# A change to a kernel

A Trainium2 kernel in raw Bass. Each change is traced through the code before it is run; then its result is given, and at the end why.

## The inputs

From the reference program:

~~~python
D_MODEL = 1024
BATCH = 1
SEQ = 1024
DEPTH = 1
DEC_BATCH = 8
DEC_SEQ = 1
PAST_LEN = 1024
PAGE_SIZE = 128
H_A = 4
DK_A = 32
DV_A = 64
GATE_RANK = 16
GATE_TAU = 16.0
GLA_CHUNK = 64
H_D = 12
DH_D = 64
DIL_CONFIGS = ((128, 1), (512, 4), (2048, 16))
MAX_WINDOW = 2048
N_BUCKETS = 32
MAX_DISTANCE = 2048
N_EXPERTS = 16
N_EXPERT_GROUPS = 4
TOP_K = 2
D_FF_EXPERT = 512
EPS = 1e-6
MIX_WIDTH = H_A * DV_A + H_D * DH_D
PROJ_SIZES = (H_A * DK_A, H_A * DK_A, H_A * DV_A, GATE_RANK, H_A * DV_A, H_D * DH_D, H_D * DH_D, H_D * DH_D)
D_IN = sum(PROJ_SIZES)
kernel_name = "hymba_gla_dilated_moe_step"
_drawn_inputs = setup_inputs
def setup_inputs(seed: int = 0) -> dict:
    key = jax.random.key(seed)
    ks = jax.random.split(key, 32)
    f32 = jnp.float32
    win = min(MAX_WINDOW, PAST_LEN)
    def nrm(k, shape, s):
        return jax.random.normal(k, shape, f32) * s
    return {
        "x_prompt": nrm(ks[0], (BATCH, SEQ, D_MODEL), 1.0),
        "x_sample": nrm(ks[1], (DEC_BATCH, DEC_SEQ, D_MODEL), 1.0),
        "state_gla": nrm(ks[2], (DEPTH, DEC_BATCH, H_A, DK_A, DV_A), 1.0),
        "cache_win_k": nrm(ks[3], (DEPTH, DEC_BATCH, win, H_D, DH_D), 1.0),
        "cache_win_v": nrm(ks[4], (DEPTH, DEC_BATCH, win, H_D, DH_D), 1.0),
        "c_prompt": nrm(ks[5], (BATCH, D_MODEL), 1.0),
        "c_sample": nrm(ks[6], (DEC_BATCH, D_MODEL), 1.0),
        "w_ada": nrm(ks[7], (DEPTH, D_MODEL, 6 * D_MODEL), 0.3 * D_MODEL ** -0.5),
        "b_ada": nrm(ks[8], (DEPTH, 6 * D_MODEL), 0.02),
        "norm1_g": 1.0 + nrm(ks[9], (DEPTH, D_MODEL), 0.02),
        "norm2_g": 1.0 + nrm(ks[10], (DEPTH, D_MODEL), 0.02),
        "w_in": nrm(ks[11], (DEPTH, D_MODEL, D_IN), D_MODEL ** -0.5),
        "w_gate_up": nrm(ks[12], (DEPTH, GATE_RANK, H_A * DK_A), GATE_RANK ** -0.5),
        "b_gate": nrm(ks[13], (DEPTH, H_A * DK_A), 0.1),
        "gla_norm_g": 1.0 + nrm(ks[14], (DEPTH, H_A * DV_A), 0.02),
        "w_o": nrm(ks[15], (DEPTH, MIX_WIDTH, D_MODEL), MIX_WIDTH ** -0.5),
        "rel_bias": nrm(ks[16], (N_BUCKETS, H_D), 0.5),
        "router_w": nrm(ks[17], (D_MODEL, N_EXPERTS), D_MODEL ** -0.5),
        "router_b": nrm(ks[18], (N_EXPERTS,), 0.01),
        "moe_w_gate": nrm(ks[19], (DEPTH, N_EXPERTS, D_MODEL, D_FF_EXPERT), D_MODEL ** -0.5),
        "moe_w_up": nrm(ks[20], (DEPTH, N_EXPERTS, D_MODEL, D_FF_EXPERT), D_MODEL ** -0.5),
        "moe_w_down": nrm(ks[21], (DEPTH, N_EXPERTS, D_FF_EXPERT, D_MODEL), D_FF_EXPERT ** -0.5),
        "final_norm_g": 1.0 + nrm(ks[22], (D_MODEL,), 0.02),
    }
def setup_inputs(seed=0):
    import zlib
    import numpy as np
    out = dict(_drawn_inputs(seed))
    spreads = {}
    factors = {'cache_win_k': 3.79,
     'cache_win_v': 3.056,
     'gla_norm_g': 38.232,
     'rel_bias': 3.68,
     'final_norm_g': 7.814,
     'norm2_g': 4.261}
    for name, (base, spread) in spreads.items():
        noise = np.random.default_rng([zlib.crc32(name.encode()), seed]).standard_normal(out[name].shape)
        drawn = base * np.exp(spread * noise) if base else spread * noise
        out[name] = __import__('jax').numpy.asarray(drawn.astype(out[name].dtype))
    for name, factor in factors.items():
        out[name] = (out[name] * factor).astype(out[name].dtype)
    return out
~~~

## The kernel

This version passes the check below. Parts that the changes do not touch are left out, as marked.

~~~python
import concourse.bass as bass
from concourse import mybir
from contextlib import ExitStack
F32 = mybir.dt.float32
F16 = mybir.dt.float16
I32 = mybir.dt.int32
U32 = mybir.dt.uint32
ALU = mybir.AluOpType
ACT = mybir.ActivationFunctionType
AX_X = mybir.AxisListType.X
P = 128
D = 1024
KC = D // P
S = 1024
NB = 8
PT = S // P
NT = PT + 1
TOK = S + NB
HA, DK, DV = 4, 32, 64
RANK = 16
HD, DH = 12, 64
PAIRS = HD // 2
GW = 2 * HA * DK + 2 * HA * DV + RANK
QW = HD * DH
NE, NG, PG = 16, 4, 4
FF = 512
MT = 2 * TOK // P + NE
# ... lines 28 to 36 left out
WS = 1024.0
# ... lines 38 to 51 left out
A_F = A_G2 + D
A_HT = A_F
A_X1 = A_F
A_MIX = A_F + NT * D
A_T = A_MIX + KC * TOK
ARENA = 53120
A_MOE = A_MIX
A_STAGE = ARENA - 3 * PIECE
class Steps:
    def __init__(self, eng, sem):
        self.eng, self.sem, self.n, self.at, self.turn, self.per = eng, sem, 0, 0, None, 0
    def value(self):
        return self.n if self.turn is None else self.turn * self.per + self.n
    def done(self, ins, wait=True):
# ... lines 66 to 69 left out
    def enter(self, turn, per):
        self.turn, self.per, self.at = turn, per, self.n
    def leave(self, turns):
        assert self.n - self.at == self.per, (self.n - self.at, self.per)
        self.turn = None
        self.n = self.at + turns * self.per
def build(nc, x_prompt, x_sample, state_gla, cache_win_k, cache_win_v, c_prompt, c_sample, w_ada, b_ada, norm1_g,
# ... lines 77 to 84 left out
    w_in_v = w_in.rearrange("l (k p) n -> p (l k) n", p=P)
# ... lines 86 to 96 left out
    h2_rows = nc.dram_tensor("h2_rows", [TOK, D], F32, kind="Internal").ap()
    slot_token = nc.dram_tensor("slot_token", [SLOTS + 2 * P, 1], U32, kind="Internal").ap()
    slot_rows = nc.dram_tensor("slot_rows", [SLOTS, D], F32, kind="Internal").ap()
    with ExitStack() as ctx:
# ... lines 101 to 103 left out
        banks = ctx.enter_context(nc.psum_tensor("banks", [P, 8 * 512], F32))
# ... lines 105 to 107 left out
        def V(off, cols, rows=P):
            return arena[0:rows, off:off + cols]
# ... lines 110 to 112 left out
        def bank(b, cols=512, rows=P, n=1):
            return banks[0:rows, 512 * b:512 * b + cols]
        _s = [A_SMALL]
        def small(cols):
            _s[0] += cols
            assert _s[0] <= A_MOD
# ... lines 119 to 144 left out
        hTh = V(A_HT, KC * TOK // 2).bitcast(F16).rearrange("p (k n) -> p k n", k=KC)
        hTl = V(A_HT + KC * TOK // 2, KC * TOK // 2).bitcast(F16).rearrange("p (k n) -> p k n", k=KC)
        mixT = V(A_MIX, KC * TOK).rearrange("p (k n) -> p k n", k=KC)
        def modrow(i, rows=33):
            return mod[0:rows, i * D:(i + 1) * D]
        def rows_of(t):
            return P if t < PT else NB
        crow = V(A_T, D, 33)
        csig = V(A_T + D, D, 33)
        wa = [V(A_T + 2 * D + s * 4096, 4096).rearrange("p (k n) -> p k n", k=KC) for s in range(3)]
        ba = [V(A_T + 2 * D + 3 * 4096 + s * 512, 512, 33) for s in range(3)]
        nrm = V(A_T + 2 * D + 3 * 4096 + 1536, 2 * D, 33)
        o_x = A_T + 2 * D + 3 * 4096 + 1536 + 2 * D
        xt = [V(o_x + s * D, D) for s in range(2)]
        bias_rows = V(A_MIX, GN, HD)
        bcA1, bcS1, sqj = V(A_MIX + 2 * D, D), V(A_MIX + 3 * D, D), V(A_MIX + 4 * D, D)
        wGh = V(A_T, KC * GW // 2).bitcast(F16).rearrange("p (k n) -> p k n", k=KC)
# ... lines 162 to 168 stand in the diff
        k2T, q4T = V(g0 + 6 * D, D), V(g0 + 7 * D, D)
        attS = [V(g0 + 8 * D + s * 512, 512) for s in range(2)]
        state = [V(g0 + 9 * D + s * 256, 256) for s in range(2)]
        dstate = V(g0 + 9 * D + 512, 256)
        g1 = g0 + 9 * D + 768
        o_sc3 = g1
        sS = V(A_CONST + _cols["oh"][0], NB * DV).rearrange("p (b v) -> p b v", b=NB)
        sc3 = V(o_sc3, 3 * NB)
        eblast = V(g1 + 24, PT)
        assert g1 + 32 <= ARENA, (g1, ARENA)
        oG = V(A_T, NT * 256).rearrange("p (t n) -> p t n", t=NT)
        tG = V(A_T + NT * 256, NT * 256).rearrange("p (t n) -> p t n", t=NT)
        blkq = [V(A_T + 2 * NT * 256 + s * 512, 512) for s in range(2)]
# ... lines 182 to 198 stand in the diff
        assert a0 <= ARENA
        zeros = V(ARENA - 512, 512)
        assert a0 <= ARENA - 512
        sqk = V(A_MOD, 2 * QW, NB).rearrange("p (g n) -> p g n", g=2)
        sqv = V(A_G2, QW, NB)
        o_sa = A_T
# ... lines 205 to 208 left out
        assert o_sb2 + 3072 + 1536 <= ARENA
# ... lines 210 to 212 left out
        selfp = V(o_sc + 1216, QW, NB)
# ... lines 214 to 219 left out
        a1 = A_T
# ... lines 221 to 227 left out
        assert a1 <= A_STAGE, (a1, A_STAGE, A_T, A_MOD, A_SMALL, _s)
# ... lines 229 to 234 left out
        sco, sel, msel, tA, tB, one1, one2, both = (R(RE) for _ in range(8))
# ... lines 236 to 247 left out
        for s in range(2):
            for parts in (w_hi, w_lo):
                parts.append([V(m0 + i * PIECE, PIECE).bitcast(F16) for i in range(2)])
# ... lines 251 to 255 left out
        assert m0 + 3 * FF <= A_STAGE
        o_used = A_CONST + _cols["cum_mid"][0]
        assert o_used + PIECE <= A_CONST + _cols["seq8"][0]
        stage = [V(A_STAGE + r * PIECE, PIECE) for r in range(3)] + [V(o_used, PIECE)]
        xg = V(A_MOD, D)
        xgTh = V(A_MOD + D, D // 2).bitcast(F16).rearrange("p (k n) -> p k n", k=KC)
        xgTl = V(A_MOD + D + D // 2, D // 2).bitcast(F16).rearrange("p (k n) -> p k n", k=KC)
# ... lines 263 to 270 left out
        csT_ok = sem("csT_ok"); ada_in = [sem(f"ada_in{s}") for s in range(3)]; ada_ps = sem("ada_ps")
# ... lines 272 to 276 left out
        wG_in = sem("wG_in"); gproj_ps = sem("gproj_ps"); gprojA = sem("gprojA"); gprojB = sem("gprojB")
# ... lines 278 to 285 left out
        wP_in = sem("wP_in"); strip_in = [sem(f"strip_in{h}") for h in range(2)]; pair_dve = sem("pair_dve"); pair_act = sem("pair_act")
        qkv_ps = sem("qkv_ps"); qkv_ok = sem("qkv_ok"); kv_out = sem("kv_out"); sq_ok = sem("sq_ok")
        qkT_ps = sem("qkT_ps"); qT_ok = sem("qT_ok"); kT_ok = sem("kT_ok"); s_ps = sem("s_ps"); s_read = sem("s_read")
        m_ok = sem("m_ok"); p_ok = sem("p_ok"); pt_ps = sem("pt_ps"); pt0_ok = sem("pt0_ok"); pt1_ok = sem("pt1_ok")
        o_ps = sem("o_ps"); o_ok = sem("o_ok"); oT_ps = sem("oT_ps"); whi_ok = sem("whi_ok"); wlo_ok = sem("wlo_ok"); v_ok = sem("v_ok")
# ... lines 291 to 317 left out
        def _(sp):
# ... lines 319 to 323 left out
            def load_ada(j, s):
                sp.dma_start(wa[s], w_ada_v[:, :, bass.ds(j * 512, 512)]).then_inc(ada_in[s], 16)
                sp.dma_start(ba[s], b_ada[0:1, bass.ds(j * 512, 512)].partition_broadcast(33)).then_inc(ada_in[s], 16)
# ... lines 327 to 336 left out
                for s in range(3):
                    sp.wait_ge(ada_added, i * 3 + (s + 1))
                    sp.nop(nofuse=True)
                    load_ada(i * 3 + (s + 3), s)
            for t in range(NT):
# ... lines 342 to 353 stand in the diff
            sp.wait_ge(snew_ok, 5)
# ... lines 355 to 365 stand in the diff
                  .then_inc(strip_in[hh], 16)
            def pair_dmas(c, last, more):
                sp.wait_ge(qkv_ok, c * NT + NT)
                sp.nop(nofuse=True)
                sp.dma_start(kp_v[:, :, bass.ds(c * P, P)], qkv[:, 0:PT, 128:256]).then_inc(kv_out, 16)
                sp.dma_start(vp_v[:, :, bass.ds(c * P, P)], qkv[:, 0:PT, 256:384]).then_inc(kv_out, 16)
                if last:
                    return
                sp.wait_ge(s_read, c * 16 + 8)
# ... lines 375 to 391 stand in the diff
                             zeros.unsqueeze(1).broadcast_to([P, MT - NE, 512])).then_inc(rows_zero, 16)
            with sp.Fori(0, PAIRS - 2) as c:
                pair_dmas(c, False, True)
            pair_dmas(PAIRS - 2, False, False)
            pair_dmas(PAIRS - 1, True, False)
# ... lines 397 to 414 left out
            def load_piece(e, p):
                src = (wg_flat, wu_flat)[p // 2][bass.ds(e * D + (p % 2) * (D // 2), D // 2), :]
                sp.dma_start(stage[p].rearrange("p (k n) -> p k n", n=FF), src.rearrange("(k p) n -> p k n", p=P))\
                  .then_inc(piece_in[p], 16)
            def load_down(e, s):
                sp.dma_start(wD[s].rearrange("p (k n) -> p k n", n=D),
                             wd_flat[bass.ds(e * FF, FF), :].rearrange("(k p) n -> p k n", p=P)).then_inc(down_in[s], 16)
            sp.dma_start(wO, w_o_v).then_inc(wO_in, 16)
            sp.dma_start(rw, router_w.rearrange("(k p) n -> p k n", p=P)).then_inc(wO_in, 16)
            for t in range(NT):
                if t >= 2:
                    sp.wait_ge(res_ok, t - 1)
                sp.dma_start(xr[t % 2][0:rows_of(t)], xp[t * P:(t + 1) * P] if t < PT else xs).then_inc(x_in[t % 2], 16)
# ... lines 428 to 431 left out
            sp.dma_start(h2_rows[S:TOK], h2[PT % 2][0:NB]).then_inc(h2_out[PT % 2], 16)
# ... lines 433 to 444 left out
            def load_expert(e, s, wait):
# ... lines 446 to 449 left out
                if wait:
                    done = sp.value_load(etab[0:1, bass.ds(e - 1, 1)], min_val=1, max_val=MT)
# ... lines 452 to 460 left out
            for t in range(NT):
                sp.wait_ge(norm_ok, 2 * NT + t + 1)
                sp.dma_start(yp[t * P:(t + 1) * P] if t < PT else ys, yA[t % YS][0:rows_of(t)]).then_inc(y_out[t % YS], 16)
# ... lines 464 to 466 left out
        def _(pool):
# ... lines 468 to 478 left out
            def keep_values(c):
                pool.wait_ge(oT_ps, c + 1)
                pool.wait_ge(qkv_ok, c * NT + NT)
                pool.nop(nofuse=True)
                nc.gpsimd.tensor_copy(vcur, qkv[:, 0:PT, 256:384]).then_inc(v_ok, 1)
# ... lines 484 to 495 left out
            for t in range(NT):
                n = rows_of(t)
                for j in range(2):
                    nc.gpsimd.indirect_dma_start(
                        slot_token, bass.IndirectOffsetOnAxis(ap=ids[0:n, 2 * t + j:2 * t + j + 1], axis=0),
# ... lines 501 to 504 left out
            def gather(t):
                pool.wait_ge(xgT_ps, t + 1)
                pool.nop(nofuse=True)
                nc.gpsimd.indirect_dma_start(
                    xg, None, h2_rows, bass.IndirectOffsetOnAxis(ap=gidx[:], axis=0)).then_inc(xg_in, 16)
# ... lines 510 to 512 left out
            def load_ids(t):
                pool.dma_start(gidx[:], slot_token[bass.ds(t * P, P), :]).then_inc(gi_in, 16)
                pool.wait_ge(gi_in, t * 16 + 16)
                pool.nop(nofuse=True)
            def expert(e):
                start = pool.value_load(etab[0:1, bass.ds(e, 1)], min_val=0, max_val=MT - 1)
                end = pool.value_load(etab[0:1, bass.ds(e + 1, 1)], min_val=1, max_val=MT)
# ... lines 520 to 531 left out
            for t in range(NT):
                n = rows_of(t)
                if t >= YS:
                    pool.wait_ge(y_out[t % YS], 16 * (t // YS))
                for j, dst in ((0, yA), (1, yB)):
                    nc.gpsimd.indirect_dma_start(
                        dst[t % YS][0:n], None, slot_rows,
                        bass.IndirectOffsetOnAxis(ap=ids[0:n, 2 * t + j:2 * t + j + 1], axis=0)).then_inc(ya_in[t % YS], 16)
        @block.scalar
        def _(act):
# ... lines 542 to 546 left out
            A(csig, crow, ACT.Exp, scale=-1.0).then_inc(neg_exp_c, 1)
            act.wait_ge(csT_ps, 1)
            A(csT.rearrange("p k m -> p (k m)"), bank(7, KC * 33), ACT.Copy).then_inc(csT_ok, 1)
            for t in range(NT):
                n = rows_of(t)
                act.wait_ge(x_in[t % 2], 16 * (t // 2 + 1))
                lk.done(A(sqj[0:n], xt[t % 2][0:n], ACT.Square, accum_out=ss[0:n, t:t + 1]))
                A(rs[0:n, t:t + 1], ss[0:n, t:t + 1], ACT.Sqrt, scale=1.0 / D, bias=eps[0:n]).then_inc(rms_ok, 1)
                if t >= 1:
                    act.wait_ge(hT_ps, t)
                    b = 2 * ((t - 1) % 2)
                    A(hTh[:, :, (t - 1) * P:t * P], banks[:, 512 * b:512 * b + 1024].rearrange("p (k n) -> p k n", k=KC),
# ... lines 559 to 571 stand in the diff
            lk.done(A(sT1, bank(2, P, NB), ACT.Abs))
            lk.done(A(T1, T1, ACT.Exp, scale=-1.0))
            lk.done(A(sT1, sT1, ACT.Exp, scale=-1.0))
            lk.done(A(T1, T1, ACT.Ln, bias=C("one")))
            A(sT1, sT1, ACT.Ln, bias=C("one", NB)).then_inc(lnz_ok, 1)
            act.wait_ge(cum_ps, 1)
            ed = Steps(act, edec_ok)
            ed.done(A(E[0], banks[:, 0:D], ACT.Exp), wait=False)
            ed.done(A(E[1], banks[:, 0:D], ACT.Exp, scale=-1.0), wait=False)
            ed.done(A(E[2], banks[:, 1024:1024 + D], ACT.Exp), wait=False)
            ed.done(A(E[3], banks[:, 2048:2048 + D], ACT.Exp), wait=False)
            ed.done(A(eblast, bank(6, PT), ACT.Exp), wait=False)
            ed.done(A(sA, sL, ACT.Exp), wait=False)
            act.wait_ge(gT_ps, 1)
            A(k2T, banks[:, 0:D], ACT.Copy).then_inc(k2T_ok, 1)
            for t in range(PT):
                act.wait_ge(att_ps, t + 1)
# ... lines 589 to 596 stand in the diff
            act.wait_ge(og_cp, NT)
            lk.done(A(tG.rearrange("p t n -> p (t n)"), oG.rearrange("p t n -> p (t n)"), ACT.Square))
            nc.scalar.sem_inc(osq_ok, 1)
            act.wait_ge(ossq_ok, 1)
            A(rs, ss, ACT.Sqrt, scale=1.0 / DV, bias=eps).then_inc(ostd_ok, 1)
            A(tG, proj[:, :, 528:784], ACT.Exp, scale=-1.0).then_inc(rexp_ok, 1)
            act.wait_ge(ogT_ps, 1)
            for c in range(2):
                lk.done(A(mixT[:, c, 0:S], banks[:, 1024 * c:1024 * c + D], ACT.Copy), wait=False)
                lk.done(A(mixT[:, c, S:TOK], bank(4 + c, NB), ACT.Copy), wait=False)
            stage_end(act, 1)
# ... lines 608 to 619 stand in the diff
            def attend(c, last):
                act.wait_ge(qkv_ok, c * NT + NT)
                qs_ = qkv[0:NB, PT].rearrange("p (g n) -> p g n", g=3)
                A(sqk[:, :, bass.ds(c * P, P)], qs_[:, 0:2], ACT.Copy).then_inc(sq_ok, 1)
                A(sqv[:, bass.ds(c * P, P)], qs_[:, 2], ACT.Copy).then_inc(sq_ok, 1)
                def exp_tile(a):
# ... lines 626 to 632 left out
                for a in range(16):
# ... lines 634 to 639 left out
                    A(pTB[a % 2][:, 0:n], bank(4, n), ACT.Copy).then_inc(pt0_ok, 1)
                    if not last:
                        if a < 2:
                            split_high(c + 1, a)
                        if a in STEP_PROJ and 1 in STEP_PROJ[a][1]:
                            t = STEP_PROJ[a][0]
                            if t == 0:
                                act.wait_ge(v_ok, c + 1)
                                act.wait_ge(sq_ok, c * 2 + 2)
                                act.wait_ge(kv_out, c * 32 + 48)
                            store_qkv(c + 1, t, 7)
                if not last:
                    store_kT(c + 1)
# ... lines 653 to 662 stand in the diff
            attend(PAIRS - 1, True)
            stage_end(act, 2)
            act.wait_ge(smax_ok, 1)
            A(srow, srow, ACT.Exp, bias=V(o_stat + 1, 1, NB * HD), accum_out=V(o_stat + 2, 1, NB * HD)).then_inc(sexp_ok, 1)
            act.wait_ge(spT_ps, 1)
            lk.done(A(spT.rearrange("p c n -> p (c n)"), bank(6, 192), ACT.Copy), wait=False)
            A(pselfT, bank(7, NB * HD, NB), ACT.Copy).then_inc(spT_ok, 1)
            stage_end(act, 3)
            for t in range(NT):
                n = rows_of(t)
                act.wait_ge(res_ok, t + 1)
                lk.done(A(sqj2[0:n], X1[0:n, t], ACT.Square, accum_out=ss[0:n, t:t + 1]))
                A(rs[0:n, t:t + 1], ss[0:n, t:t + 1], ACT.Sqrt, scale=1.0 / D, bias=eps[0:n]).then_inc(rms_ok, 1)
# ... lines 676 to 679 left out
                A(h2T[:, :, 0:w], banks[:, 2048:2048 + KC * w].rearrange("p (k n) -> p k n", k=KC), ACT.Copy).then_inc(h2T_ok, 1)
            act.wait_ge(lr_ps, NT)
            A(sco[:, 0:PT * NE], bank(6, PT * NE), ACT.Exp, scale=-1.0).then_inc(rexp2, 1)
            act.wait_ge(cleared, 7)
            A(sco[0:NB, PT * NE:RE], bank(7, NE, NB), ACT.Exp, scale=-1.0).then_inc(rexp2, 1)
            def split_piece(e, s, p):
                act.wait_ge(piece_in[p], e * 16 + 16)
                A(w_hi[s][p // 2][:, (p % 2) * PIECE:(p % 2 + 1) * PIECE], stage[p], ACT.Copy, scale=WS).then_inc(phi_ok, 1)
# ... lines 688 to 690 left out
            split_piece(0, 0, 3)
            nc.scalar.sem_inc(y_cp, 1)
            nc.scalar.sem_inc(yrow_out, 16)
            act.wait_ge(route_ok, 1)
            def high_rows(t):
                act.wait_ge(xgT_ps, t + 2)
# ... lines 697 to 703 stand in the diff
                gl.done(A(sg, bank(2), ACT.Abs, scale=1.0 / WS))
                gl.done(A(sg, sg, ACT.Exp, scale=-1.0))
                A(sg, sg, ACT.Ln, bias=C("one")).then_inc(gln_ok, 1)
                act.wait_ge(gsub_ok, t + 1)
                A(sg, sg, ACT.Exp).then_inc(gexp_ok, 1)
# ... lines 709 to 714 stand in the diff
                act.wait_ge(yrow_out, t * 16 + 16)
                A(yM, banks[:, 512 * 5:512 * 7], ACT.Copy).then_inc(y_cp, 1)
                act.wait_ge(y_cp, t + 2)
                act.dma_start(slot_rows[bass.ds(t * P, P), :], yM).then_inc(yrow_out, 16)
            def expert(e, s, last):
                start = act.value_load(etab[0:1, bass.ds(e, 1)], min_val=0, max_val=MT - 1)
                end = act.value_load(etab[0:1, bass.ds(e + 1, 1)], min_val=1, max_val=MT)
# ... lines 722 to 734 left out
            for t in range(NT + 1):
                if t < NT:
                    n = rows_of(t)
                    act.wait_ge(ya_in[t % YS], 32 * (t // YS + 1))
                    ya = yA[t % YS][0:n]
                    A(ya, ya, ACT.Copy, scale=w12[0:n, 2 * t:2 * t + 1]).then_inc(ya_sc, 1)
# ... lines 741 to 743 left out
                n = rows_of(u)
                act.wait_ge(res_ok, NT + t)
                lk.done(A(sqj3[0:n], X1[0:n, u], ACT.Square, accum_out=ss[0:n, u:u + 1]))
                A(rs[0:n, u:u + 1], ss[0:n, u:u + 1], ACT.Sqrt, scale=1.0 / D, bias=eps[0:n]).then_inc(rms_ok, 1)
        @block.vector
        def _(dve):
# ... lines 750 to 754 left out
            cl.done(v.memset(V(A_HT, TOK, 32), 0.0), wait=False)
# ... lines 756 to 768 left out
            with dve.Fori(0, 4) as i:
                ad.enter(i, 3)
                for s in range(3):
                    dve.wait_ge(ada_ps, i * 3 + (s + 1))
                    ad.done(v.tensor_tensor(mod[:, bass.ds(i * 1536 + s * 512, 512)], bank(4 + s, 512, 33), ba[s], ALU.add), wait=False)
# ... lines 774 to 779 left out
            def low_hT(t):
                n, b = rows_of(t), 2 * (t % 2)
                dve.wait_ge(hT_hi, t + 1)
                v.tensor_tensor(hTl[:, :, t * P:t * P + n], banks[:, 512 * b:512 * b + KC * n].rearrange("p (k n) -> p k n", k=KC),
                                hTh[:, :, t * P:t * P + n], ALU.subtract).then_inc(hT_ok, 1)
            for t in range(NT):
                n = rows_of(t)
# ... lines 787 to 789 left out
                if t == 0:
                    dve.wait_ge(bc_ok, 2)
                ga, sh = (bcA1, bcS1) if t < PT else (modrow(SC1, NB), modrow(SH1, NB))
                lk.done(v.scalar_tensor_tensor(out=x, in0=x, scalar=rs[0:n, t:t + 1], in1=ga, op0=ALU.mult, op1=ALU.mult))
                v.tensor_tensor(x, x, sh, ALU.add).then_inc(norm_ok, 1)
                if t >= 1:
# ... lines 796 to 807 stand in the diff
                v.tensor_scalar(proj[0:n, t, 512:GW], bank(5 + 2 * (t % 2), GW - 512, n), 1.0 / WS, None, ALU.mult).then_inc(gprojB, 1)
            lk.done(v.memset(blkq[0], 0.0), wait=False)
            lk.done(v.memset(blkq[1], 0.0), wait=False)
            lk.done(v.memset(qz, 0.0), wait=False)
            cl.done(v.memset(oG[:, PT], 0.0), wait=False)
            dve.wait_ge(gl_ps, 1)
            dve.wait_ge(dve_link, lk.n)
            lk.done(v.tensor_copy(glT[0:RANK, 0:S], banks[0:RANK, 0:S]), wait=False)
            v.tensor_copy(glT[0:RANK, S:TOK], bank(2, NB, RANK)).then_inc(gl_ok, 1)
            dve.wait_ge(gl_ok, 1)
            dve.wait_ge(dve_link, lk.n)
            nc.vector.sem_inc(gl_ok, 1)
            dve.wait_ge(lnz_ok, 1)
            lk.done(v.tensor_scalar(L, banks[:, 0:D], 0.0, 1.0 / 16, ALU.min, ALU.mult), wait=False)
            lk.done(v.tensor_scalar(sL, bank(2, P, NB), 0.0, 1.0 / 16, ALU.min, ALU.mult))
# ... lines 823 to 828 stand in the diff
            for n_, (e, src, is_q) in enumerate(((0, qv, 1), (1, kv, 0), (2, kv, 0), (3, qv, 1))):
                dve.wait_ge(edec_ok, e + 1)
                if is_q:
                    so.done(v.scalar_tensor_tensor(out=E3[e], in0=src, scalar=DK ** -0.5, in1=E3[e], op0=ALU.mult, op1=ALU.mult), wait=False)
                else:
# ... lines 834 to 853 left out
            dve.wait_ge(sc3_ps, 1)
            v.tensor_copy(sc3, bank(0, 3 * NB)).then_inc(sc3_ok, 1)
            dve.wait_ge(sc3_ok, 1)
            lk.done(v.tensor_tensor(kz, proj[0:NB, PT, P:2 * P].unsqueeze(1).broadcast_to([NB, NB, P]),
                                    ident[0:NB, 0:NB].unsqueeze(2).broadcast_to([NB, NB, P]), ALU.mult))
            qzv = qz.rearrange("p (h n) -> p h n", h=HA)
# ... lines 860 to 866 stand in the diff
            kvp = banks[:, 2048:4096].rearrange("p (b n) -> p b n", b=NB)
            for h in range(HA):
                r = slice(32 * h, 32 * h + 32)
                sn.done(v.tensor_tensor(sS[r], sS[r], kvp[r, :, DV * h:DV * h + DV], ALU.add), wait=False)
            dve.wait_ge(osq_ok, 1)
# ... lines 872 to 878 left out
            lk.done(v.tensor_scalar(tG, tG, 1.0, None, ALU.add))
            lk.done(v.reciprocal(tG, tG))
            lk.done(v.tensor_tensor(tG, tG, proj[:, :, 528:784], ALU.mult))
            v.tensor_tensor(oG, oG, tG, ALU.mult).then_inc(og_ok, 1)
            stage_end(dve, 1)
# ... lines 884 to 894 stand in the diff
                                banks[:, 0:1024].rearrange("p (t n) -> p t n", t=PT), DH ** -0.5, None,
                                ALU.mult).then_inc(qT_ok, 1)
            def attend(c, last):
                def bias_max(a):
                    hh, i = a // PT, a % PT
# ... lines 900 to 919 left out
                for a in range(16):
# ... lines 921 to 932 left out
                    if a in (1, 2) and not last:
                        split_low(c + 1, a - 1)
                scale_out(15)
                if not last:
                    store_qT(c + 1)
# ... lines 938 to 945 stand in the diff
                attend(c, False)
                lk.leave(PAIRS - 1)
            attend(PAIRS - 1, True)
            stage_end(dve, 2)
            v.tensor_copy(ohb, ident[0:NB, 0:NB].unsqueeze(2).broadcast_to([NB, NB, P])).then_inc(ohb_ok, 1)
# ... lines 951 to 954 left out
            for b in range(NB):
# ... lines 956 to 959 left out
                q = banks[:, 1024 * (b % 2):1024 * (b % 2) + QW]
                v.tensor_tensor(prod.rearrange("p (c n) -> p c n", c=2), kCb[b % 2], q.unsqueeze(1).broadcast_to([P, 2, QW]),
# ... lines 962 to 980 left out
            lk.done(v.tensor_copy(mixT[0:64, 2:KC, S:TOK], so3[0:64, :, :, 0]), wait=False)
            v.tensor_copy(mixT[64:128, 2:KC, S:TOK], so3[64:128, :, :, 1]).then_inc(smix_ok, 1)
            stage_end(dve, 3)
            for t in range(NT):
                n = rows_of(t)
# ... lines 986 to 1025 left out
            lk.done(v.tensor_scalar(gsel, gsel, 1.0, 1e30, ALU.subtract, ALU.mult))
# ... lines 1027 to 1059 left out
            lk.done(v.tensor_tensor(cE, tE.unsqueeze(1).broadcast_to([P, NE, NE]), C("before").rearrange("p (e f) -> p e f", e=NE), ALU.mult))
# ... lines 1061 to 1073 left out
            def split_piece(e, s, p):
                dve.wait_ge(phi_ok, e * PIECES + (p + 1))
                part = slice((p % 2) * PIECE, (p % 2 + 1) * PIECE)
                v.scalar_tensor_tensor(out=w_lo[s][p // 2][:, part], in0=stage[p], scalar=WS,
                                       in1=w_hi[s][p // 2][:, part], op0=ALU.mult, op1=ALU.subtract).then_inc(plo_ok, 1)
# ... lines 1079 to 1083 left out
            first_link = lk.n
            def low_rows(t):
                dve.wait_ge(xgT_hi, t + 1)
                v.tensor_tensor(xgTl.rearrange("p k n -> p (k n)"), banks[:, 0:D], xgTh.rearrange("p k n -> p (k n)"),
                                ALU.subtract).then_inc(xgT_ok, 1)
            def tile(t, split):
# ... lines 1090 to 1096 stand in the diff
                v.tensor_tensor(sg, gmin, sg, ALU.subtract).then_inc(gsub_ok, 1)
                dve.wait_ge(gexp_ok, t + 1)
                lk.done(v.tensor_tensor(sg, sg, bank(2), ALU.mult))
                dve.wait_ge(u_ps, t + 1)
                dve.wait_ge(hidT_ps, t + 1)
# ... lines 1102 to 1107 stand in the diff
                start = dve.value_load(etab[0:1, bass.ds(e, 1)], min_val=0, max_val=MT - 1)
                end = dve.value_load(etab[0:1, bass.ds(e + 1, 1)], min_val=1, max_val=MT)
                tile(start, (lambda p: None) if last else (lambda p: split_piece(e + 1, 1 - s, p)))
                with dve.If(end - start - 1):
                    with dve.Fori(start + 1, end) as t:
                        tile(t, lambda p: None)
# ... lines 1114 to 1122 left out
            for t in range(NT + 1):
                if t < NT:
                    n = rows_of(t)
# ... lines 1126 to 1134 left out
                n = rows_of(u)
# ... lines 1136 to 1140 left out
        def _(pe):
# ... lines 1142 to 1156 left out
            with pe.Fori(0, 4) as i:
                for s in range(3):
# ... lines 1159 to 1161 left out
                    last.then_inc(ada_ps, 1)
            pe.wait_ge(bias_ok, 3)
            for t in range(NT):
                n = rows_of(t)
# ... lines 1166 to 1172 left out
            stage_end(pe, 0)
            def products(out, t, wh, wl, ks, first, last):
                n = rows_of(t)
                tok = slice(t * P, t * P + n)
                for k in ks:
                    mm(out, hTh[:, k, tok], wh(k), start=(first and k == ks[0]), stop=False)
# ... lines 1179 to 1194 stand in the diff
            for t in range(PT):
                tr(banks[0:RANK, t * P:(t + 1) * P], proj[:, t, 512:528], ident)
            tr(bank(2, NB, RANK), proj[0:NB, PT, 512:528], ident[0:NB, 0:NB]).then_inc(gl_ps, 1)
            pe.wait_ge(gl_ok, 2)
            wgu = V(o_wgu, P, RANK + 1)
            pe.wait_ge(vec_in, 96)
            for t in range(PT):
                mm(banks[:, t * P:(t + 1) * P], glT[0:RANK + 1, t * P:(t + 1) * P], wgu, start=True, stop=True)
            mm(bank(2, P, NB), glT[0:RANK + 1, S:TOK], wgu, start=True, stop=True).then_inc(z_ps, 1)
# ... lines 1204 to 1213 left out
                tr(banks[:, t * P:(t + 1) * P], E[1][:, t * P:(t + 1) * P], ident)
            for t in range(PT):
                tr(banks[:, 1024 + t * P:1024 + (t + 1) * P], E[3][:, t * P:(t + 1) * P], ident)
            for t in range(PT):
                last = tr(banks[:, 2048 + t * P:2048 + (t + 1) * P], E[0][:, t * P:(t + 1) * P], ident)
# ... lines 1219 to 1224 stand in the diff
                    pe.wait_ge(att_cp, t - 1)
                mm(bank(t % 2), k2T[:, t * P:(t + 1) * P], blkq[t % 2], start=True, stop=True).then_inc(att_ps, 1)
# ... lines 1227 to 1232 stand in the diff
                    pe.wait_ge(og_cp, t - 1)
                ob = bank(2 + t % 2, 256)
                mm(ob, q4T[:, t * P:(t + 1) * P], state[t % 2], start=True, stop=True, skip_group_check=True)
                for h in range(HA):
# ... lines 1237 to 1248 stand in the diff
            pe.wait_ge(snew_ok, 5)
            for h in range(HA):
                for b in range(NB):
                    last = mm(bank(0, 256, NB)[:, DV * h:DV * h + DV], qz[:, (h * NB + b) * NB:(h * NB + b + 1) * NB], sS[:, b],
                              start=(b == 0), stop=(b == NB - 1))
            last.then_inc(so_ps, 1)
            pe.wait_ge(og_ok, 1)
            for c in range(2):
                for t in range(PT):
                    tr(banks[:, 1024 * c + t * P:1024 * c + (t + 1) * P], oG[:, t, c * P:(c + 1) * P], ident)
                last = tr(bank(4 + c, NB), oG[0:NB, PT, c * P:(c + 1) * P], ident[0:NB, 0:NB])
            last.then_inc(ogT_ps, 1)
            stage_end(pe, 1)
            nc.tensor.sem_inc(oT_ps, 1)
# ... lines 1263 to 1273 stand in the diff
                if 1 in halves:
                    last.then_inc(qkv_ps, 1)
            def turn_qk(c):
                pe.wait_ge(qkv_ok, c * NT + NT)
                for j in range(2):
                    for t in range(PT):
                        last = tr(banks[:, 1024 * j + t * P:1024 * j + (t + 1) * P], qkv[:, t, j * P:(j + 1) * P], ident)
                last.then_inc(qkT_ps, 1)
            def attend(c, last_pair):
                def scores(a):
                    hh, i = a // PT, a % PT
                    r = slice(DH * hh, DH * hh + DH)
# ... lines 1286 to 1319 left out
                for a in range(16):
                    if a >= 1:
                        values(a - 1)
                    if a in STEP_PROJ and not last_pair:
                        project_tile(c + 1, *STEP_PROJ[a], 7)
                    turn(a)
                    if a + 2 < 16:
                        scores(a + 2)
                values(15)
                if not last_pair:
                    pe.wait_ge(s_read, c * 16 + 16)
                    turn_qk(c + 1)
                pe.wait_ge(o_ok, c * 16 + 16)
# ... lines 1333 to 1340 stand in the diff
            attend(PAIRS - 1, True)
            stage_end(pe, 2)
            pe.wait_ge(ohb_ok, 1)
            for b in range(NB):
                if b >= 2:
# ... lines 1346 to 1348 left out
                mm(banks[:, o + 512:o + QW], ohb[:, b], sqk[:, 0, 512:QW], start=True, stop=True).then_inc(qb_ps, 1)
# ... lines 1350 to 1373 left out
            def project(t):
                n = rows_of(t)
# ... lines 1376 to 1382 left out
            def route(t):
                n = rows_of(t)
# ... lines 1385 to 1439 left out
            def expert(e, s, turn):
                start = pe.value_load(etab[0:1, bass.ds(e, 1)], min_val=0, max_val=MT - 1)
                end = pe.value_load(etab[0:1, bass.ds(e + 1, 1)], min_val=1, max_val=MT)
# ... lines 1443 to 1486 left out
    put("before", np.tile((np.arange(NE)[None, :] < np.arange(NE)[:, None]).reshape(1, -1), (P, 1)))
# ... lines 1488 to 1516 left out
~~~

## The check

Each version is built for the chip and then run in the instruction-level simulator with its race detector on. The run must end, and the outputs must be finite and agree with the reference within bounds. A version can fail by a data race, a semaphore race, a deadlock, NaN or inf, wrong values, a read of memory that it has not written, or a refusal by the build. The simulator fills memory that was never written with NaN and refuses most reads of bytes that still belong to an earlier tile.

## Change 1, to the kernel above

~~~diff
--- before.py
+++ after.py
@@ -162,7 +162,7 @@
         wGl = V(A_T + KC * GW // 2, KC * GW // 2).bitcast(F16).rearrange("p (k n) -> p k n", k=KC)
         proj = V(A_T + KC * GW, NT * GW).rearrange("p (t n) -> p t n", t=NT)
         g0 = A_T + KC * GW + NT * GW
-        wG = V(g0, KC * GW).rearrange("p (k n) -> p k n", k=KC)
+        wG = V(A_T + KC * GW, KC * GW).rearrange("p (k n) -> p k n", k=KC)
         o_T1, o_L, o_E = g0, g0 + D, g0 + 2 * D
         T1, L = V(o_T1, D), V(o_L, D)
         E = [V(o_E + i * D, D) for i in range(4)]
@@ -182,17 +182,23 @@
         qz = V(A_T + 2 * NT * 256 + 1024, HA * NB * NB)
         o_st = A_T + 2 * NT * 256 + 1024 + HA * NB * NB
         sT1, sL, sA = V(o_st, P, NB), V(o_st + P, P, NB), V(o_st + 2 * P, P, NB)
-        kz = V(o_T1, NB * P, NB).rearrange("q (b n) -> q b n", b=NB)
+        kz = V(o_E + 3 * D, NB * P, NB).rearrange("q (b n) -> q b n", b=NB)
         glT = V(A_MIX, TOK, 32)
-        a0 = A_T
-        wP = V(a0, KC * 384).rearrange("p (k g n) -> p k g n", k=KC, g=3); a0 += KC * 384
-        wPh = V(a0, KC * 192).bitcast(F16).rearrange("p (k n) -> p k n", k=KC); a0 += KC * 192
-        wPl = V(a0, KC * 192).bitcast(F16).rearrange("p (k n) -> p k n", k=KC); a0 += KC * 192
-        qkv = V(a0, NT * 384).rearrange("p (t n) -> p t n", t=NT); a0 += NT * 384
+        def pair_weights(at):
+            return (V(at, KC * 384).rearrange("p (k g n) -> p k g n", k=KC, g=3),
+                    V(at + KC * 384, KC * 192).bitcast(F16).rearrange("p (k n) -> p k n", k=KC),
+                    V(at + KC * 576, KC * 192).bitcast(F16).rearrange("p (k n) -> p k n", k=KC))
+        wP, wPh, wPl = pair_weights(A_T)
+        w0, w0h, w0l = pair_weights(A_MIX + 2 * TOK)
+        a0 = A_T + KC * 768
         vcur = V(a0, D).rearrange("p (t n) -> p t n", t=PT); a0 += D
         qT, kT = V(a0, D), V(a0 + D, D); a0 += 2 * D
         strip = V(a0, 2 * D).rearrange("p (h n) -> p h n", h=2); a0 += 2 * D
         sB = [V(a0 + s * D, D) for s in range(2)]; a0 += 2 * D
+        assert a0 <= g0
+        a0 = g0
+        qkv = V(a0, NT * 384).rearrange("p (t n) -> p t n", t=NT); a0 += NT * 384
+        assert a0 <= o_E + 2 * D
         pB = [V(a0 + s * D, D) for s in range(2)]; a0 += 2 * D
         pTB = [V(a0 + s * D, D) for s in range(2)]; a0 += 2 * D
         oB = V(a0, D).rearrange("p (t n) -> p t n", t=PT); a0 += D
@@ -342,12 +348,20 @@
                 if t >= 2:
                     sp.wait_ge(hT_ps, t - 1)
                 sp.dma_start(xt[t % 2][0:rows_of(t)], xp[t * P:(t + 1) * P] if t < PT else xs).then_inc(x_in[t % 2], 16)
+                if t in (2, 4):
+                    sp.wait_ge(ada_ps, 12)
+                    k = slice(2 * t - 4, 2 * t)
+                    sp.dma_start(wG[:, k], w_in_v[:, k, 0:GW]).then_inc(wG_in, 16)
             sp.wait_ge(bias_ok, 3)
             sp.dma_start(dist_bias.rearrange("(h n) -> h n", h=HD), bias_rows).then_inc(gout, 16)
             sp.wait_ge(gout, 16)
             stage_end(sp, 0)
-            sp.dma_start(wG, w_in_v[:, :, 0:GW]).then_inc(wG_in, 16)
             sp.dma_start(sS, sgla).then_inc(wG_in, 16)
+            w_pair = w_in_v[:, :, GW:GW + 3 * QW].rearrange("p k (g n) -> p k g n", g=3)
+            def load_w(c, w):
+                for g in range(3):
+                    sp.dma_start(w[:, :, g], w_pair[:, :, g, bass.ds(c * P, P)]).then_inc(wP_in, 16)
+            load_w(0, w0)
             sp.wait_ge(state_ok, 1 + PT)
             for h in range(HA):
                 sp.dma_start(gla_state_p[0, 0, h], state[PT % 2][32 * h:32 * h + 32, DV * h:DV * h + DV]).then_inc(gout, 16)
@@ -355,11 +369,7 @@
             sp.dma_start(sgla_out, sS).then_inc(gout, 16)
             sp.wait_ge(gout, 16 * (HA + 2))
             stage_end(sp, 1)
-            w_pair = w_in_v[:, :, GW:GW + 3 * QW].rearrange("p k (g n) -> p k g n", g=3)
             sp.sem_inc(kv_out, 16)
-            def load_w(c):
-                for g in range(3):
-                    sp.dma_start(wP[:, :, g], w_pair[:, :, g, bass.ds(c * P, P)]).then_inc(wP_in, 16)
             def load_strip(c, hh):
                 v = dist_bias[bass.ds(c * (2 * GN) + hh * GN, D)]
                 sp.dma_start(strip[:, hh], bass.AP(tensor=v.tensor, offset=v.offset, ap=[[1, P], [1, D]]))\
@@ -375,17 +385,15 @@
                 sp.nop(nofuse=True)
                 load_strip(c + 1, 0)
                 if more:
-                    sp.wait_ge(wlo_ok, c * 2 + 5)
+                    sp.wait_ge(wlo_ok, c * 2 + 6)
                     sp.nop(nofuse=True)
-                    load_w(c + 2)
+                    load_w(c + 2, wP)
                 sp.wait_ge(s_read, c * 16 + 16)
                 sp.nop(nofuse=True)
                 load_strip(c + 1, 1)
-            load_w(0)
             load_strip(0, 0)
             load_strip(0, 1)
-            sp.wait_ge(wlo_ok, 3)
-            load_w(1)
+            load_w(1, wP)
             sp.wait_ge(cleared, 6)
             for h in range(2):
                 sp.dma_start(slot_rows[NE * P:, 512 * h:512 * h + 512].rearrange("(t p) n -> p t n", p=P),
@@ -559,13 +567,25 @@
                       ACT.Copy).then_inc(hT_hi, 1)
             act.wait_ge(hT_ps, NT)
             A(hTh[:, :, S:TOK], bank(2 * (PT % 2), KC * NB).rearrange("p (k n) -> p k n", k=KC), ACT.Copy).then_inc(hT_hi, 1)
+            act.wait_ge(wG_in, 32)
+            for j in range(2):
+                k = slice(4 * j, 4 * j + 4)
+                A(wGh[:, k], wG[:, k], ACT.Copy, scale=WS).then_inc(whi_ok, 1)
             stage_end(act, 0)
-            act.wait_ge(wG_in, 32)
-            A(wGh, wG, ACT.Copy, scale=WS).then_inc(whi_ok, 1)
+            def split_high_part(j, w, high):
+                k = slice(4 * j, 4 * j + 4)
+                A(high[:, k].rearrange("p k (g n) -> p k g n", g=3), w[:, k], ACT.Copy, scale=WS).then_inc(whi_ok, 1)
+            def store_qkv(c, t, b):
+                n = rows_of(t)
+                act.wait_ge(qkv_ps, c * NT + (t + 1))
+                A(qkv[0:n, t], bank(b, 384, n), ACT.Copy, scale=1.0 / WS).then_inc(qkv_ok, 1)
             for t in range(NT):
                 n = rows_of(t)
                 act.wait_ge(gproj_ps, t + 1)
                 A(proj[0:n, t, 0:512], bank(4 + 2 * (t % 2), 512, n), ACT.Copy, scale=1.0 / WS).then_inc(gprojA, 1)
+            act.wait_ge(wP_in, 48)
+            for j in range(2):
+                split_high_part(j, w0, w0h)
             act.wait_ge(z_ps, 1)
             z = banks[:, 0:D]
             lk.done(A(T1, z, ACT.Abs))
@@ -589,8 +609,10 @@
                 if t >= 2:
                     act.wait_ge(og_ps, t - 1)
                 A(attS[t % 2], bank(t % 2), ACT.Copy).then_inc(att_cp, 1)
+                store_qkv(0, t, 6)
                 act.wait_ge(og_ps, t + 1)
                 A(oG[:, t], bank(2 + t % 2, 256), ACT.Copy).then_inc(og_cp, 1)
+            store_qkv(0, PT, 6)
             act.wait_ge(so_ps, 1)
             act.wait_ge(cleared, 5)
             A(oG[0:NB, PT], bank(0, 256, NB), ACT.Copy).then_inc(og_cp, 1)
@@ -608,12 +630,7 @@
             nc.scalar.sem_inc(pair_act, 1)
             def split_high(c, j):
                 act.wait_ge(wP_in, c * 48 + 48)
-                k = slice(4 * j, 4 * j + 4)
-                A(wPh[:, k].rearrange("p k (g n) -> p k g n", g=3), wP[:, k], ACT.Copy, scale=WS).then_inc(whi_ok, 1)
-            def store_qkv(c, t, b):
-                n = rows_of(t)
-                act.wait_ge(qkv_ps, c * NT + (t + 1))
-                A(qkv[0:n, t], bank(b, 384, n), ACT.Copy, scale=1.0 / WS).then_inc(qkv_ok, 1)
+                split_high_part(j, wP, wPh)
             def store_kT(c):
                 act.wait_ge(qkT_ps, c + 1)
                 A(kT, banks[:, 1024:2048], ACT.Copy).then_inc(kT_ok, 1)
@@ -653,10 +670,6 @@
                 act.wait_ge(oT_ps, c + 2)
                 A(mixT[:, bass.ds(c + 2, 1), 0:512].rearrange("p a (t n) -> p (a t) n", t=4),
                   bank(4).rearrange("p (t n) -> p t n", t=4)[:, :, ::-1], ACT.Copy).then_inc(pair_act, 1)
-            split_high(0, 0)
-            split_high(0, 1)
-            for t in range(NT):
-                store_qkv(0, t, t % 4)
             store_kT(0)
             with act.Fori(0, PAIRS - 1) as c:
                 attend(c, False)
@@ -697,7 +710,6 @@
                 A(xgTh.rearrange("p k n -> p (k n)"), banks[:, 0:D], ACT.Copy).then_inc(xgT_hi, 1)
             def tile(t, split):
                 split(0)
-                split(1)
                 gl = Steps(act, gabs_ok)
                 gl.enter(t, 2)
                 act.wait_ge(g_ps, t + 1)
@@ -709,6 +721,7 @@
                 act.wait_ge(hidT_ps, t + 2)
                 A(hidT, bank(4), ACT.Copy).then_inc(hidT_ok, 1)
                 high_rows(t + 1)
+                split(1)
                 split(2)
                 split(3)
                 act.wait_ge(y_ps, t + 1)
@@ -796,12 +809,21 @@
                     low_hT(t - 1)
             low_hT(PT)
             stage_end(dve, 0)
+            for j in range(2):
+                k = slice(4 * j, 4 * j + 4)
+                dve.wait_ge(whi_ok, j + 1)
+                v.scalar_tensor_tensor(out=wGl[:, k], in0=wG[:, k], scalar=WS, in1=wGh[:, k], op0=ALU.mult,
+                                       op1=ALU.subtract).then_inc(wlo_ok, 1)
+            dve.wait_ge(wlo_ok, 2)
             cl.done(v.memset(proj[:, PT], 0.0), wait=False)
             lk.done(v.memset(glT, 1.0), wait=False)
             lk.done(v.memset(state[0], 0.0), wait=False)
             dve.wait_ge(cleared, 4)
-            dve.wait_ge(whi_ok, 1)
-            v.scalar_tensor_tensor(out=wGl, in0=wG, scalar=WS, in1=wGh, op0=ALU.mult, op1=ALU.subtract).then_inc(wlo_ok, 1)
+            def split_low_part(j, w, high, low):
+                k = slice(4 * j, 4 * j + 4)
+                v.scalar_tensor_tensor(out=low[:, k].rearrange("p k n -> p (k n)"), in0=w[:, k].rearrange("p k g n -> p (k g n)"),
+                                       scalar=WS, in1=high[:, k].rearrange("p k n -> p (k n)"), op0=ALU.mult,
+                                       op1=ALU.subtract).then_inc(wlo_ok, 1)
             for t in range(NT):
                 n = rows_of(t)
                 dve.wait_ge(gproj_ps, t + 1)
@@ -823,6 +845,9 @@
             lo = Steps(dve, loga_ok)
             lo.done(v.scalar_tensor_tensor(out=L, in0=T1, scalar=-1.0 / 16, in1=L, op0=ALU.mult, op1=ALU.add))
             lo.done(v.scalar_tensor_tensor(out=sL, in0=sT1, scalar=-1.0 / 16, in1=sL, op0=ALU.mult, op1=ALU.add))
+            for j in range(2):
+                dve.wait_ge(whi_ok, j + 3)
+                split_low_part(j, w0, w0h, w0l)
             E3 = [e.rearrange("p (t n) -> p t n", t=PT) for e in E]
             qv, kv = proj[:, 0:PT, 0:P], proj[:, 0:PT, P:2 * P]
             so = Steps(dve, scaled_ok)
@@ -860,7 +885,7 @@
             for h in range(HA):
                 lk.done(v.tensor_scalar(qzv[32 * h:32 * h + 32, h, 0:64:9], sc3[32 * h:32 * h + 32, 2 * NB:3 * NB], DK ** -0.5, None, ALU.mult))
             nc.vector.sem_inc(sc3_ok, 1)
-            dve.wait_ge(wG_in, 32)
+            dve.wait_ge(wG_in, 48)
             sn = Steps(dve, snew_ok)
             sn.done(v.tensor_tensor(sS, sS, sc3[:, 0:NB].unsqueeze(2).broadcast_to([P, NB, DV]), ALU.mult))
             dve.wait_ge(kv_ps, 1)
@@ -884,11 +909,8 @@
             nc.vector.sem_inc(pair_dve, 1)
             cl.done(v.memset(zeros, 0.0), wait=False)
             def split_low(c, j):
-                dve.wait_ge(whi_ok, c * 2 + (j + 2))
-                k = slice(4 * j, 4 * j + 4)
-                v.scalar_tensor_tensor(out=wPl[:, k].rearrange("p k n -> p (k n)"), in0=wP[:, k].rearrange("p k g n -> p (k g n)"),
-                                       scalar=WS, in1=wPh[:, k].rearrange("p k n -> p (k n)"), op0=ALU.mult,
-                                       op1=ALU.subtract).then_inc(wlo_ok, 1)
+                dve.wait_ge(whi_ok, c * 2 + (j + 3))
+                split_low_part(j, wP, wPh, wPl)
             def store_qT(c):
                 dve.wait_ge(qkT_ps, c + 1)
                 v.tensor_scalar(qT.rearrange("p (t n) -> p t n", t=PT)[:, :, ::-1],
@@ -938,8 +960,6 @@
                 dve.wait_ge(oT_ps, c + 2)
                 v.tensor_copy(mixT[:, bass.ds(c + 2, 1), 512:1024].rearrange("p a (t n) -> p (a t) n", t=4),
                               bank(5).rearrange("p (t n) -> p t n", t=4)[:, :, ::-1]).then_inc(pair_dve, 1)
-            split_low(0, 0)
-            split_low(0, 1)
             store_qT(0)
             with dve.Fori(0, PAIRS - 1) as c:
                 lk.enter(c, 16)
@@ -1090,7 +1110,6 @@
                 lk.n = first_link
                 lk.enter(t, 2)
                 split(0)
-                split(1)
                 dve.wait_ge(gabs_ok, t * 2 + 1)
                 lk.done(v.tensor_scalar(gmin, bank(2), 0.0, 1.0 / WS, ALU.min, ALU.mult))
                 dve.wait_ge(gln_ok, t + 1)
@@ -1102,6 +1121,7 @@
                 v.scalar_tensor_tensor(out=hid, in0=sg, scalar=1.0 / (WS * WS), in1=bank(3), op0=ALU.mult,
                                        op1=ALU.mult).then_inc(hid_ok, 1)
                 low_rows(t + 1)
+                split(1)
                 split(2)
                 split(3)
             def expert(e, s, last):
@@ -1179,16 +1199,18 @@
                     mm(out, hTh[:, k, tok], wl(k), start=False, stop=False)
                     done = mm(out, hTl[:, k, tok], wh(k), start=False, stop=(last and k == ks[-1]))
                 return done
-            pe.wait_ge(wlo_ok, 1)
             for t in range(NT):
                 n = rows_of(t)
                 if t >= 2:
                     pe.wait_ge(gprojA, t - 1)
                     pe.wait_ge(gprojB, t - 1)
                 b = 4 + 2 * (t % 2)
-                for o, w, bb in ((0, 512, b), (512, GW - 512, b + 1)):
-                    last = products(bank(bb, w, n), t, lambda k: wGh[:, k, o:o + w], lambda k: wGl[:, k, o:o + w],
-                                    range(KC), True, True)
+                for j in range(2):
+                    if t == 0:
+                        pe.wait_ge(wlo_ok, j + 1)
+                    for o, w, bb in ((0, 512, b), (512, GW - 512, b + 1)):
+                        last = products(bank(bb, w, n), t, lambda k: wGh[:, k, o:o + w], lambda k: wGl[:, k, o:o + w],
+                                        range(4 * j, 4 * j + 4), j == 0, j == 1)
                 last.then_inc(gproj_ps, 1)
             pe.wait_ge(gprojB, NT)
             pe.wait_ge(gprojA, NT)
@@ -1219,6 +1241,13 @@
             last.then_inc(gT_ps, 1)
             pe.wait_ge(k2T_ok, 1)
             pe.wait_ge(q4T_ok, 1)
+            def project_first(t):
+                if t == 0:
+                    pe.wait_ge(wlo_ok, 4)
+                else:
+                    pe.wait_ge(qkv_ok, t)
+                products(bank(6, 384, rows_of(t)), t, lambda k: w0h[:, k], lambda k: w0l[:, k], range(KC), True,
+                         True).then_inc(qkv_ps, 1)
             for t in range(PT):
                 pe.wait_ge(blk_ok, t + 1)
                 if t >= 2:
@@ -1227,6 +1256,7 @@
                 if t >= 1:
                     pe.wait_ge(state_ok, t + 1)
                 mm(bank(7, 256), E[2][:, t * P:(t + 1) * P], proj[:, t, 256:512], start=True, stop=True).then_inc(ds_ps, 1)
+                project_first(t)
                 pe.wait_ge(att_ok, t + 1)
                 pe.wait_ge(state_ok, t + 1)
                 if t >= 2:
@@ -1237,12 +1267,14 @@
                     last = mm(ob[:, DV * h:DV * h + DV], attS[t % 2][:, P * h:P * h + P], proj[:, t, 256 + DV * h:256 + DV * h + DV],
                               start=False, stop=True, skip_group_check=True)
                 last.then_inc(og_ps, 1)
+            project_first(PT)
             pe.wait_ge(att_cp, PT)
             for j, src in enumerate((sA, proj[0:NB, PT, P:2 * P], proj[0:NB, PT, 0:P])):
                 last = tr(bank(0, 3 * NB)[:, j * NB:(j + 1) * NB], src, ident[0:NB, 0:NB])
             last.then_inc(sc3_ps, 1)
             pe.wait_ge(sc3_ok, 2)
             pe.wait_ge(state_ok, PT + 1)
+            pe.wait_ge(qkv_ok, NT)
             for b in range(NB):
                 last = mm(banks[:, 2048 + 256 * b:2048 + 256 * b + 256], kz[:, b], proj[0:NB, PT, 256:512], start=True, stop=True)
             last.then_inc(kv_ps, 1)
@@ -1263,11 +1295,9 @@
             def project_tile(c, t, halves, b):
                 if 0 in halves:
                     if t == 0:
-                        pe.wait_ge(wlo_ok, c * 2 + 3)
-                    elif b == 7:
+                        pe.wait_ge(wlo_ok, c * 2 + 4)
+                    else:
                         pe.wait_ge(qkv_ok, c * NT + t)
-                    elif t >= 4:
-                        pe.wait_ge(qkv_ok, c * NT + (t - 3))
                 for h in halves:
                     last = products(bank(b, 384, rows_of(t)), t, lambda k: wPh[:, k], lambda k: wPl[:, k],
                                     range(4 * h, 4 * h + 4), h == 0, h == 1)
@@ -1333,8 +1363,6 @@
                 for t in range(PT):
                     last = tr(banks[:, 2048 + t * P:2048 + (t + 1) * P], oB[:, t], ident)
                 last.then_inc(oT_ps, 1)
-            for t in range(NT):
-                project_tile(0, t, (0, 1), t % 4)
             turn_qk(0)
             with pe.Fori(0, PAIRS - 1) as c:
                 attend(c, False)
~~~

### Trace

1. Hunks in order.
- Views: `wG` moves to `A_T + KC * GW`.
- `kz` moves to `o_E + 3 * D`. New `w0`, `w0h`, `w0l` sit at `A_MIX + 2 * TOK`. `qkv` and the buffers after it restart at `g0`.
- SP: `wG` loads in two halves in stage 0. `load_w(0, w0)` runs in stage 1. The `wlo_ok` threshold becomes `c * 2 + 6`, and `load_w(1, wP)` has no wait.
- ACT: two `wGh` splits before `stage_end(act, 0)`, `w0` splits after the `proj` stores, `store_qkv(0, t, 6)` in the GLA loop. MoE `split(1)` moves later.
- DVE: two `wGl` splits, `w0l` splits after `lo`, `wG_in` wait of 48, `split_low` offset 3, MoE `split(1)` later.
- PE: gate projection in k halves, `project_first` into bank 6, an added wait `qkv_ok, NT`, `project_tile` waits changed, and the stage 2 first projection removed.

2. Space, in words. GW = 784, so `proj` is A_T+6272..13328 and g0 = A_T+13328. Lower part: 6144 + 1024 + 2048 + 2048 + 2048 = 13312 ≤ 13328. `qkv` takes 3456 ≤ 4096, which meets the second assert. Then pB, pTB and oB end at g0+8576 = A_T+21904; adding 512 for `zeros` gives 22416. The older assert places g1+32 = A_T+23344 within ARENA, so all these asserts hold. `w0` ends at A_MIX+2064+6144 = 8208, below A_T at 8256.

3. Does the early `wG` load hit live stage 0 data? `wG` is A_T+6272..12544. `wa` slots are 2048..14336; `ba` starts at 14336, `nrm` at 15872, `xt` at 17920. Only `wa[1]` and `wa[2]` overlap, and PE reads them. Four trips of three `last.then_inc(ada_ps, 1)` give 12, and `sp.wait_ge(ada_ps, 12)` precedes both halves. At t=2, k is 0..4; at t=4 it is 4..8. `wGh` (0..3136) covers `crow`, `csig` and part of `wa[0]`, and is written only after `wG_in` reaches 32, itself behind that wait.

4. Can the `wG_in` wait of 32 be met by the wrong increments? The `sS` DMA is issued after `stage_end(sp, 0)`, while ACT waits for 32 before `stage_end(act, 0)`. Only the two halves can fill it. DVE then needs all 48 for `sS`. The body of `stage_end` is left out; the existing code relies on it as an all-engine stage boundary.

5. `wG` now lies under `proj` tiles 0..7. ACT writes `proj[0:n, 0]` after `gproj_ps` 1. PE reaches that after `wlo_ok` 1 and 2, and each low split waited on `whi_ok, j + 1`. Both readers have therefore finished. DVE's own `gprojB` writes follow `dve.wait_ge(wlo_ok, 2)`.

6. The memset of `proj[:, PT]` now comes after the `wlo_ok` increments. Could ACT's tile 8 store pass it? PE at t=8 waits `gprojB` 7, and DVE makes those increments only after `dve.wait_ge(cleared, 4)`. The memset starts at A_T+12544, exactly the end of `wG`. Ordered.

7. PE halves: with j=0, bank b starts, then bank b+1 starts; with j=1 both continue with `first` false and stop at k=7. A `first_mm` clear is per bank × quadrant, as the Trainium skill's PSUM page says, so the two open groups do not disturb each other.

8. Counts. whi: gate 1,2; w0 3,4; pair 1 gives 5,6. `split_low(1, 0)` waits 5, and (5, 1) waits 14 = 2 + 12. wlo: gate 1,2; w0 3,4; pair 1 gives 5,6. `project_tile(1, 0)` waits 6. `load_w(c + 2, wP)` at c=0 waits 6, when both pair 1 splits have read `wP`; at c=3 it waits 12, which is pair 4. `wP_in`: pair 0 gives 48, and pair 1 reaches 96, issued only after stage 1.

9. Is `w0` disturbed in stage 1? `glT` is A_MIX..+1032 and the stage 1 `mixT` writes are c=0,1, below +2064. The stage 0 uses (`bias_rows`, `bcA1`, `sqj`) end at the boundary. Pair outputs `mixT[:, c+2]` cover `w0` only in stage 2. The low split's ACT input is closed by `whi_ok, j + 3`.

10. Is `qkv` at g0..g0+3456 over live T1, L, E[0] or E[1]? Its first store follows `att_ps` 1, issued by PE after the E[1], E[3] and E[0] transposes. T1 and L were consumed before those exponentials. E[2], still read by the `ds_ps` matmul, begins at g0+4096. Some of DVE's lines between the scaling and `sc3_ps` are left out; nothing printed reads E[0] or E[1] later.

11. `kz` is now over E[3], 1024 words in 8 rows. DVE writes it after `sc3_ps`, long past `gT_ps`. PE reads it after `sc3_ok` 2. `qkv` and `kz` do not meet, since `kz` starts at g0+5120.

12. Bank 6. Its earlier content feeds `eblast`, read by ACT before the `k2T` copy; PE waits `k2T_ok`, and the skill's PSUM page calls ScalarE's queue strict FIFO. PE t=0 waits `wlo_ok` 4; t=4 waits `qkv_ok` 4; t=8 waits 8. Attention uses banks 0 and 1, outputs 2 and 3, and `ds` bank 7. The `kz` matmuls write banks 4..7 after `pe.wait_ge(qkv_ok, NT)`, so the last ACT read of bank 6 is done.

13. Deadlock in that loop? At t=0 PE posts `att_ps` 1, then `qkv_ps` 1. ACT copies `attS`, stores tile 0 (`qkv_ok` 1), then waits `og_ps` 1. PE waits `att_ok`, fed by `att_cp`, then posts `og_ps` 1. At t=4 PE needs `qkv_ok` 4, made by ACT on trip 3 before its `og_ps` wait. After the loop PE posts `qkv_ps` 9 on `qkv_ok` 8, and ACT stores tile 8 before waiting `so_ps`. No cycle appears. The early w0 splits also close: ACT needs only SP's DMA, and DVE needs only ACT.

14. Stage 2 start: `turn_qk(0)` waits `qkv_ok` 9, already reached, and writes banks 0..3, whose `ogT` contents ACT read before its `stage_end`. `load_w(1, wP)` overwrites `oG` and `tG`, also finished. Removing the `t >= 4` branch is matched by removing its only four-bank caller; bank 7 keeps waits of c*9+t for t≥1.

15. MoE: both engines move `split(1)` behind the next rows step, preserving the phi order 0,1,2,3. DVE waits on the phi of `split(1)` only after `low_rows`, while ACT's `high_rows` precedes its split; no printed wait in between needs piece 1. The writes come later, so they are no less ordered after the former expert's readers. SP's load lines are partly left out.

16. Operands: the new weight copies and subtractions use SBUF inputs at partition 0 with the same fp32 and fp16 forms, and bank 6 holds 384 columns. The riskiest access is the `qkv` store over T1..E[1] during GLA, closed by `act.wait_ge(att_ps, t + 1)` after `gT_ps`, together with bank 6 reuse closed by `pe.wait_ge(qkv_ok, NT)`. No fault was found in printed lines; the remaining risk is in omitted ones. The forecast is a pass.

Verdict before the run: it passes the check (chance of passing: 85 in 100).

### Result

The version passed the check.

## Why change 1 passed

A near version failed with a data race:

~~~text
PsumBankConflict: PSUM bank conflict (core 0): PE WRITE(banks) and the earlier Activation READ(banks) both use PSUM bank 6, partitions 0-31, and nothing orders them: the earlier instruction is Activation instruction #80 and engine PE is only synchronized with Activation instructions through #78.
Prior Instruction I-1230 : ACT Activation wait:S[qkv_ps]>=9 out=[dt.float32@arena_set+45072:[[53120, 8], [1, 384]]] in=[dt.float32@banks_set+3072:[[4096, 8], [1, 384]], 0, 0.0009765625, 0] func=ActivationFunctionType.Copy  update:S[qkv_ok]++1
[cut]
~~~

From that version to this one:

~~~diff
--- before.py
+++ after.py
@@ -1275,4 +1275,5 @@
             pe.wait_ge(sc3_ok, 2)
             pe.wait_ge(state_ok, PT + 1)
+            pe.wait_ge(qkv_ok, NT)
             for b in range(NB):
                 last = mm(banks[:, 2048 + 256 * b:2048 + 256 * b + 256], kz[:, b], proj[0:NB, PT, 256:512], start=True, stop=True)
~~~

The easiest break is the hand-over of PSUM bank 6 after the GLA loop. The change projects pair 0 there, and `store_qkv(0, PT, 6)` is the last read, on ACT. PE then runs eight `kz` matmuls at `2048 + 256 * b`; b = 4 and 5 fall in bank 6 (columns 3072 to 3583).

`project_first(PT)` waits only `qkv_ok` 8, which covers tiles 0 to 7. Tile 8's read starts after `qkv_ps` 9. `att_cp`, `sc3_ok` 2 and `state_ok` do not cover that ACT copy. `pe.wait_ge(qkv_ok, NT)` does: its ninth increment is attached to the copy.

The near version lacks just that line. Its message names an ACT read waiting `qkv_ps>=9` at banks offset 3072, counted in fp32 elements (bank 6, 8 rows by 384), against a PE write. That is the tile 8 store; the PE side is likely the `kz` matmul with b = 4. PE was synchronized only through Activation #78, likely the tile 7 store.

The rule is in the message, and the PSUM page agrees: different engines on one bank and quadrant need an order, and the chip raises `PSUM_COLLISION` instead of stalling. Without the wait a chip could collide; not run there.

The trace in hindsight. Step 12 decided it: it followed bank 6 from `store_qkv` to the `kz` matmuls in banks 4..7 and closed it with `pe.wait_ge(qkv_ok, NT)`; step 16 ranked that reuse among the riskiest. Step 4 (`stage_end`), step 10 (DVE lines before `sc3_ps`), step 13 (`att_ok` "fed by `att_cp`") and step 15 (SP's load lines) rested on left-out code. The pass settles these doubts for the simulator only, as it does the deadlock question.

To carry over. When a PSUM bank gains a use inside a loop, find the other engine's last read, including the tail tile after the loop, and check that what the next writer of that bank waits for covers that read (here the read's own increment), since a wait made for an earlier tile stops one short.
